# A change to a kernel

A Trainium2 kernel in Tile for eight cores. Each change is traced through the code before it is run; then its result is given, and at the end why.

## The inputs

From the reference program:

~~~python
D_MODEL = 1024
BATCH = 1
SEQ = 256
DEPTH = 2
EPS = 1e-6
ROPE_THETA = 10000.0
BLOCK = 128
MLA_HEADS = 4
MLA_Q_RANK = 256
MLA_KV_RANK = 128
MLA_NOPE = 128
MLA_ROPE = 64
MLA_V = 128
MLA_QK = MLA_NOPE + MLA_ROPE
MLA_WIDTH = MLA_HEADS * MLA_V
SWA_HEADS = 8
SWA_KV_HEADS = 2
SWA_HEAD_DIM = 64
WINDOW = 128
SWA_WIDTH = SWA_HEADS * SWA_HEAD_DIM
MIX_WIDTH = MLA_WIDTH + SWA_WIDTH
IN_SPLITS = (MLA_Q_RANK, MLA_KV_RANK, MLA_ROPE,
             SWA_HEADS * SWA_HEAD_DIM, SWA_KV_HEADS * SWA_HEAD_DIM, SWA_KV_HEADS * SWA_HEAD_DIM)
IN_COLS = sum(IN_SPLITS)
D_FF = 2816
kernel_name = "hybrid_mla_swa_sink_macaron"
_drawn_inputs = setup_float32
def setup_float32(seed: int = 0) -> dict:
    key = jax.random.key(0)
    ks = iter(jax.random.split(key, 32))
    def w(shape, fan_in):
        return jax.random.normal(next(ks), shape, jnp.float32) * (fan_in ** -0.5)
    def gain(shape):
        return 1.0 + 0.02 * jax.random.normal(next(ks), shape, jnp.float32)
    L = DEPTH
    return {
        "x": jax.random.normal(next(ks), (BATCH, SEQ, D_MODEL), jnp.float32),
        "ffn1_norm": gain((L, D_MODEL)),
        "ffn1_w_gate": w((L, D_MODEL, D_FF), D_MODEL),
        "ffn1_w_up": w((L, D_MODEL, D_FF), D_MODEL),
        "ffn1_w_down": w((L, D_FF, D_MODEL), D_FF),
        "mix_norm": gain((L, D_MODEL)),
        "w_in": w((L, D_MODEL, IN_COLS), D_MODEL),
        "mla_q_a_norm": gain((L, MLA_Q_RANK)),
        "mla_w_q_b": w((L, MLA_Q_RANK, MLA_HEADS * MLA_QK), MLA_Q_RANK),
        "mla_kv_a_norm": gain((L, MLA_KV_RANK)),
        "mla_w_kv_b": w((L, MLA_KV_RANK, MLA_HEADS * (MLA_NOPE + MLA_V)), MLA_KV_RANK),
        "mla_q_norm": gain((L, MLA_QK)),
        "mla_k_norm": gain((L, MLA_QK)),
        "swa_q_norm": gain((L, SWA_HEAD_DIM)),
        "swa_k_norm": gain((L, SWA_HEAD_DIM)),
        "swa_sinks": 0.5 * jax.random.normal(next(ks), (L, SWA_HEADS), jnp.float32),
        "mla_out_norm": gain((L, MLA_WIDTH)),
        "swa_out_norm": gain((L, SWA_WIDTH)),
        "w_o": w((L, MIX_WIDTH, D_MODEL), MIX_WIDTH),
        "ffn2_norm": gain((L, D_MODEL)),
        "ffn2_w_gate": w((L, D_MODEL, D_FF), D_MODEL),
        "ffn2_w_up": w((L, D_MODEL, D_FF), D_MODEL),
        "ffn2_w_down": w((L, D_FF, D_MODEL), D_FF),
    }
def setup_float32(seed=0):
    import zlib
    import numpy as np
    out = dict(_drawn_inputs(seed))
    spreads = {}
    factors = {'ffn1_norm': 4.358,
     'mla_q_a_norm': 6.119,
     'mla_kv_a_norm': 3.104,
     'mla_q_norm': 6.181,
     'mla_k_norm': 6.209,
     'swa_q_norm': 6.41,
     'swa_k_norm': 6.016,
     'swa_sinks': 30.481,
     'mla_out_norm': 11.49,
     'swa_out_norm': 11.419,
     'ffn2_norm': 7.879}
    for name, (base, spread) in spreads.items():
        noise = np.random.default_rng([zlib.crc32(name.encode()), seed]).standard_normal(out[name].shape)
        drawn = base * np.exp(spread * noise) if base else spread * noise
        out[name] = __import__('jax').numpy.asarray(drawn.astype(out[name].dtype))
    for name, factor in factors.items():
        out[name] = (out[name] * factor).astype(out[name].dtype)
    return out
def setup_inputs():
    return {k: jnp.asarray(v).astype(jnp.bfloat16) for k, v in setup_float32(0).items()}
~~~

## The kernel

This version passes the check below.

~~~python
import numpy as np
import ml_dtypes
from concourse import mybir
import concourse.bass as bass
BF = mybir.dt.bfloat16
F16 = mybir.dt.float16
F32 = mybir.dt.float32
ALU = mybir.AluOpType
ACTF = mybir.ActivationFunctionType
AXX = mybir.AxisListType.X
CORES = ("core_a", "core_b", "hbm")
EPS = 1e-6
FT = (128, 128, 96)
def input_shard_spec():
    return {
        "ffn1_w_gate": (None, None, CORES),
        "ffn1_w_up": (None, None, CORES),
        "ffn1_w_down": (None, CORES, None),
        "ffn2_w_gate": (None, None, CORES),
        "ffn2_w_up": (None, None, CORES),
        "ffn2_w_down": (None, CORES, None),
        "mla_w_q_b": (None, None, ("core_a", "core_b")),
        "mla_w_kv_b": (None, None, ("core_a", "core_b")),
        "swa_sinks": (None, CORES),
    }
def _consts():
    p = np.arange(128)
    ident = np.eye(128, dtype=np.float32)
    neg = np.float32(-1e30)
    prev = np.where(p[None, :] > p[:, None], 0.0, neg)
    diag = np.where(p[None, :] <= p[:, None], 0.0, neg)
    fold = np.zeros((128, 128), np.float32)
    for i in range(64):
        for a in (i, i + 64):
            for b in (i, i + 64):
                fold[a, b] = 1.0
    blk = np.zeros((128, 128), np.float32)
    blk[:64, :64] = 1.0
    blk[64:, 64:] = 1.0
    cb = np.concatenate([ident, prev, diag, fold, blk], 1).astype(ml_dtypes.bfloat16)
    pos = np.arange(256, dtype=np.float32)
    inv = (1.0 / (np.float32(10000.0) ** (np.arange(0, 64, 2, dtype=np.float32) / 64))).astype(np.float32)
    ang = (pos[:, None] * inv[None, :]).astype(np.float32)
    cos, sin = np.cos(ang).T, np.sin(ang).T
    trig = np.concatenate([cos, cos, -sin, sin], 0).astype(np.float32)
    return cb, np.ascontiguousarray(trig)
def kernel(tc, ins, outs):
    nc = tc.nc
    out = outs[0]
    V, S, T, G = nc.vector, nc.scalar, nc.tensor, nc.gpsimd
    cb_np, trig_np = _consts()
    cb_d = nc.inline_tensor(cb_np, name="cst_bf")
    trig_d = nc.inline_tensor(trig_np, name="cst_trig")
    pid = nc.sync.partition_id()
    S.preload_act_table_set("natural_log_exp_and_others")
    with (
        tc.sbuf_pool(name="w", bufs=1) as wp,
        tc.sbuf_pool(name="wk", bufs=2) as wk,
        tc.psum_pool(name="pa", bufs=4) as pa,
        tc.psum_pool(name="pd", bufs=2) as pd,
        tc.psum_pool(name="ps", bufs=2) as ps,
    ):
        NR = 72
        rows = wp.tile([NR, 128], BF, name="rows")
        V.memset(rows[:], 0.0)
        xt = [wp.tile([128, 1024], BF, name=f"xt{b}") for b in range(2)]
        cb = wp.tile([128, 640], BF, name="cb")
        rows0 = wp.tile([8, 128], BF, name="rows0")
        nc.scalar.dma_start(out=rows0[:], in_=ins["ffn1_norm"][0].rearrange("(a p) -> a p", p=128))
        nc.sync.dma_start(out=xt[0][:], in_=ins["x"][0, 0:128, :])
        nc.scalar.dma_start(out=cb[:], in_=cb_d[:, :])
        ident, maskp, foldm, blkm = cb[:, 0:128], cb[:, 128:384], cb[:, 384:512], cb[:, 512:640]
        rows2 = wp.tile([16, 128], BF, name="rows2")
        sk = wp.tile([1, 2], BF, name="sk")
        trig = wp.tile([128, 256], F32, name="trig")
        def load_rows():
            def ld(r, n, ap, c0=0, c1=128):
                nc.sync.dma_start(out=rows[r:r + n, c0:c1], in_=ap)
            ld(0, 16, ins["ffn1_norm"][:, :].rearrange("l (a p) -> (l a) p", p=128))
            ld(16, 16, ins["mix_norm"][:, :].rearrange("l (a p) -> (l a) p", p=128))
            ld(32, 16, ins["ffn2_norm"][:, :].rearrange("l (a p) -> (l a) p", p=128))
            ld(48, 4, ins["mla_q_a_norm"][:, :].rearrange("l (a p) -> (l a) p", p=128))
            ld(52, 2, ins["mla_kv_a_norm"][:, :])
            ld(54, 2, ins["mla_q_norm"][:, 0:128])
            ld(56, 2, ins["mla_k_norm"][:, 0:128])
            for r0, nm, o in ((64, "mla_q_norm", 128), (66, "mla_k_norm", 128), (68, "swa_q_norm", 0), (70, "swa_k_norm", 0)):
                ld(r0, 2, ins[nm][:, o:o + 64], 0, 64)
            V.tensor_copy(rows[64:72, 64:96], rows[64:72, 32:64])
            V.tensor_copy(rows[64:72, 96:128], rows[64:72, 0:32])
            nc.sync.dma_start(out=trig[:], in_=trig_d[:, :])
            nc.sync.dma_start(out=rows2[:, 0:64], in_=ins["mla_out_norm"][:, :].rearrange("l (a p) -> (l a) p", p=64))
            nc.sync.dma_start(out=rows2[:, 64:128], in_=ins["swa_out_norm"][:, :].rearrange("l (a p) -> (l a) p", p=64))
            nc.sync.dma_start(out=sk[:], in_=ins["swa_sinks"][:, :].rearrange("l o -> o l"))
        xo = wp.tile([32, 1024], BF, name="xo")
        WG, WU, WD = {}, {}, {}
        pending = []
        def fetch(behind=None, us=2.6):
            while pending and us >= pending[0][0]:
                t, fn = pending.pop(0)
                us -= t
                d = fn()
                if behind is not None:
                    tc.add_manual_dep(
                        d.ins, behind.ins.name,
                        mybir.DependencyInfo(mybir.DependencyClass.Sync, mybir.DependencyReason.DATA),
                        reason="weights queue behind the exchange")
        def piece(us, out_, in_, post=None):
            def go():
                d = nc.sync.dma_start(out=out_, in_=in_)
                if post is not None:
                    post()
                return d
            pending.append((us, go))
        def load_ffn(l, w, first=False):
            nm = f"ffn{w}"
            for D, k in ((WG, "gate"), (WU, "up")):
                t = wp.tile([128, 8, 384], BF, name=f"W{k}{l}{w}", tag=f"W{k}", bufs=2)
                G.memset(t[:, :, 352:384], 0.0)
                src = ins[f"{nm}_w_{k}"][l].rearrange("(a p) f -> p a f", p=128)
                D[l, w] = t
                if first:
                    nc.sync.dma_start(out=t[:, :, 0:352], in_=src)
                    if k == "gate":
                        nc.sync.dma_start(out=xt[1][:], in_=ins["x"][0, 128:256, :])
                else:
                    for a in (0, 4):
                        piece(1.1, t[:, a:a + 4, 0:352], src[:, a:a + 4])
            t = wp.tile([128, 3, 1024], BF, name=f"Wd{l}{w}", tag="Wd", bufs=2)
            src = ins[f"{nm}_w_down"][l]
            if first:
                nc.sync.dma_start(out=t[:, 0:2, :], in_=src[0:256, :].rearrange("(a p) d -> p a d", p=128))
                nc.sync.dma_start(out=t[0:96, 2, :], in_=src[256:352, :])
            else:
                for a in range(3):
                    P = FT[a]
                    piece(0.8, t[0:P, a, :], src[128 * a:128 * a + P, :])
            WD[l, w] = t
        WIN, WQB, WKV, WO = {}, {}, {}, {}
        def load_mix(l):
            q = wp.tile([128, 2, 256], BF, name=f"WQB{l}")
            kv = wp.tile([128, 192], BF, name=f"WKV{l}")
            WQB[l], WKV[l] = q, kv
            if l == 0:
                WQB[l] = wp.tile([128, 2, 256], F32, name="WQB32")
                WKV[l] = wp.tile([128, 192], F32, name="WKV32")
            def qpost():
                G.tensor_copy(q[:, :, 192:224], q[:, :, 160:192])
                G.tensor_copy(q[:, :, 224:256], q[:, :, 128:160])
                if l == 0:
                    G.tensor_copy(WQB[l][:], q[:])
            def kvpost():
                if l == 0:
                    G.tensor_copy(WKV[l][:], kv[:])
            w = wp.tile([128, 8, 832], BF, name=f"WIN{l}", tag="WIN")
            src = ins["w_in"][l].rearrange("(a p) f -> p a f", p=128)
            def swap(o):
                def go():
                    G.tensor_copy(w[:, :, o + 64:o + 96], w[:, :, o + 32:o + 64])
                    G.tensor_copy(w[:, :, o + 96:o + 128], w[:, :, o:o + 32])
                return go
            piece(0.73, w[:, :, 448:512], src[:, :, bass.ds(pid * 64 + 448, 64)], swap(448))
            piece(0.73, w[:, :, 576:640], src[:, :, bass.ds((pid // 4) * 64 + 960, 64)], swap(576))
            piece(0.73, w[:, :, 704:768], src[:, :, 384:448], swap(704))
            for a in (0, 4):
                piece(1.2, w[:, a:a + 4, 0:384], src[:, a:a + 4, 0:384])
            piece(0.73, w[:, :, 384:448], src[:, :, bass.ds((pid // 4) * 64 + 1088, 64)])
            piece(0.55, q[:, :, 0:192], ins["mla_w_q_b"][l].rearrange("(a p) f -> p a f", p=128), qpost)
            piece(0.18, kv[:, 0:128], ins["mla_w_kv_b"][l][:, 0:128])
            piece(0.09, kv[:, 128:192], ins["mla_w_kv_b"][l][:, bass.ds((pid % 2) * 64 + 128, 64)], kvpost)
            WIN[l] = w
            o = wp.tile([128, 8, 1024], BF, name=f"WO{l}", tag="WO")
            for r in (0, 4):
                for b in (0, 1):
                    piece(1.57, o[64 * b:64 * b + 64, r:r + 4], ins["w_o"][l][512 * b:512 * b + 512, :].rearrange("(r p) d -> p r d", p=64)[:, r:r + 4])
            WO[l] = o
        load_ffn(0, 1, True)
        for h in range(2):
            nc.sync.dma_start(out=xo[16 * h:16 * h + 16, :], in_=ins["x"][0, bass.ds(pid * 16 + 128 * h, 16), :])
        load_rows()
        load_mix(0)
        load_ffn(0, 2)
        fetch(None, 10.0)
        def const(nm, dt, val=None, src=None):
            t = wp.tile([128, 128], dt, name=nm)
            if src is None:
                V.memset(t[:], val)
            else:
                V.tensor_copy(t[:], src)
            return t[:]
        ones = const("ones", BF, 1.0)
        ones16 = const("ones16", F16, 1.0)
        halves16 = const("halves16", F16, 0.5)
        ident16 = const("ident16", F16, src=ident)
        blk16 = const("blk16", F16, src=blkm)
        fold = {0: const("fold32", F32, src=foldm), 1: const("fold16", F16, src=foldm)}
        epst = wp.tile([128, 1], F32, name="epst")
        V.memset(epst[:], EPS)
        def rsq(o, i, scale=1.0, bias=None):
            if bias is None:
                S.activation(o, i, ACTF.Ln, scale=scale)
            else:
                S.activation(o, i, ACTF.Ln, scale=scale, bias=bias)
            S.activation(o, o, ACTF.Exp, scale=-0.5)
        SQ = 1.0 / 16
        SS = 256.0
        g0ps = ps.tile([128, 8], BF, name="g0ps", tag="s")
        T.transpose(g0ps[:], rows0[:], ident[0:8, 0:8])
        gc0 = wp.tile([128, 8], F32, name="gc0")
        V.tensor_copy(gc0[:], g0ps[:])
        def bc(ap, n):
            return ap.unsqueeze(2).to_broadcast([128, ap.shape[1], n])
        XT, R0 = {}, {}
        def prelude(b):
            tp = pa.tile([128, 8, 128], BF, name="tp", tag="a")
            for dt in range(8):
                T.transpose(tp[:, dt, :], xt[b][:, 128 * dt:128 * dt + 128], ident)
            X0 = wp.tile([128, 2, 8, 128], BF, name=f"XT{b}")
            xg0 = wk.tile([128, 8, 128], F32, name="xg0", tag="big", bufs=1)
            for c in (slice(0, 4), slice(4, 8)):
                V.tensor_tensor(xg0[:, c], tp[:, c], bc(gc0[:, c], 128), ALU.mult)
                S.activation(X0[:, 0, c], xg0[:, c], ACTF.Copy)
                V.tensor_tensor(X0[:, 1, c], xg0[:, c], X0[:, 0, c], ALU.subtract)
            sq = wk.tile([128, 8, 128], BF, name="sq0", tag="Y")
            S.activation(sq[:], tp[:], ACTF.Square)
            XT[b] = X0
            return sq
        def prelude_r(b, sq):
            mp = ps.tile([128, 128], F32, name="mp0", tag="s")
            for dt in range(8):
                T.matmul(mp[:], ones, sq[:, dt, :], start=(dt == 0), stop=(dt == 7))
            r0 = wp.tile([128, 128], F32, name=f"r0_{b}")
            rsq(r0[:], mp[:], 1.0 / 1024, epst[:])
            R0[b] = r0
        X = {}
        gc = wp.tile([128, NR], F32, name="gc")
        gout = wp.tile([128, 16], F32, name="gout")
        sink = wp.tile([128, 2], F32, name="sink")
        nsink = wp.tile([128, 2], F32, name="nsink")
        gqk = wp.tile([128, 2], F32, name="gqk")
        def prelude2():
            gps = ps.tile([128, NR], BF, name="gps", tag="s")
            T.transpose(gps[:], rows[:], ident[0:NR, 0:NR])
            V.tensor_copy(gc[:], gps[:])
            xop = ps.tile([128, 8, 32], BF, name="xop", tag="s")
            for dt in range(8):
                T.transpose(xop[:, dt, :], xo[:, 128 * dt:128 * dt + 128], ident[0:32, 0:32])
            for h in range(2):
                X[h] = wp.tile([128, 8, 16], F32, name=f"X0_{h}")
                V.tensor_copy(X[h][:], xop[:, :, 16 * h:16 * h + 16])
            g2ps = ps.tile([128, 16], BF, name="g2ps", tag="s")
            T.transpose(g2ps[:], rows2[:], ident[0:16, 0:16])
            V.tensor_copy(gout[:], g2ps[:])
            skp = ps.tile([128, 2], F32, name="skp", tag="s")
            T.matmul(skp[:], ones[0:1, :], sk[:], start=True, stop=True)
            V.tensor_copy(sink[:], skp[:])
            V.tensor_scalar(nsink[:], sink[:], -1.0, None, ALU.mult)
            V.scalar_tensor_tensor(gqk[:], gc[:, 54:56], 192.0 ** -0.5, gc[:, 56:58], ALU.mult, ALU.mult)
        TR, TQ = {}, {}
        def tables(l, V, hs=(0, 1)):
            if l not in TR:
                TR[l] = wp.tile([128, 2, 3, 128], F32, name=f"TR{l}", tag="TR")
                TQ[l] = wp.tile([128, 2, 2, 128], F32, name=f"TQ{l}", tag="TQ")
            tr, tq = TR[l], TQ[l]
            for h in hs:
                tg = trig[:, 128 * h:128 * h + 128]
                V.tensor_scalar(tr[:, h, 0, :], tg, gc[:, 68 + l:69 + l], 0.125, ALU.mult, ALU.mult)
                V.tensor_scalar(tr[:, h, 1, :], tg, gc[:, 70 + l:71 + l], None, ALU.mult)
                V.tensor_scalar(tr[:, h, 2, :], tg, gc[:, 66 + l:67 + l], None, ALU.mult)
                V.tensor_copy(tq[:, h, 0, :], gqk[:, l:l + 1].to_broadcast([128, 128]))
                V.tensor_scalar(tq[:, h, 1, :], tg, gc[:, 64 + l:65 + l], 192.0 ** -0.5, ALU.mult, ALU.mult)
        stages = [(l, s) for l in range(2) for s in ("f1", "mx", "f2")]
        RS, AGX = {}, {}
        for (l, s) in stages:
            for h in range(2):
                k = (l, s, h)
                RS[k] = wp.tile([128, 8, 16 if s == "mx" else 128], F32 if (l, s) == (0, "f1") else F16, name=f"RS{l}{s}{h}")
                if (l, s) == stages[-1]:
                    AGX[k] = wp.tile([128, 1024], BF, name=f"AGX{l}{s}{h}")
                elif (l, s) == stages[0]:
                    AGX[k] = wp.tile([128, 8, 2, 8, 16], F16, name=f"AGX{l}{s}{h}")
                else:
                    AGX[k] = wp.tile([128, 8, 1, 8, 16], F16, name=f"AGX{l}{s}{h}")
        shared = [t[:] for d in (RS, AGX) for t in d.values()]
        with tc.collective(replica_groups=[list(range(8))], shared_outs=shared, sems=24) as cc:
            sems = iter(cc.sems)
            def a2a(dst, src):
                sem = next(sems)
                cc.remote_dma_broadcast_einops(dst, src, remote_sem=sem, rearrange="R p S f -> S p R f")
                cc.wait_inc(sem, 16, acquire=[dst])
            def ag(dst, src, pat="R p f -> S p R f"):
                sem = next(sems)
                cc.remote_dma_broadcast_einops(dst, src, remote_sem=sem, repeat=pat)
                cc.wait_inc(sem, 16, acquire=[dst])
            def ffn_up(l, w, h, xins, rB):
                g = pa.tile([128, 384], F32, name="g", tag="a")
                u = pa.tile([128, 384], F32, name="u", tag="a")
                nq = len(xins(0))
                def up(dst, W):
                    for t in range(3):
                        for dt in range(8):
                            xs = xins(dt)
                            for j, xx in enumerate(xs):
                                T.matmul(dst[:, 128 * t:128 * t + 128], W[:, dt, 128 * t:128 * t + 128], xx,
                                         start=(dt == 0 and j == 0), stop=(dt == 7 and j == len(xs) - 1))
                        if t < 2:
                            yield (0.53 * nq, 0.0)
                yield from up(g, WG[l, w])
                yield (0.53 * nq, 0.0)
                if rB is None and (l, w) == (0, 1):
                    prelude_r(h, SQ0[h])
                    rB = R0[h][:]
                r3 = None if rB is None else rB.unsqueeze(1).to_broadcast([128, 3, 128])
                def v3(t):
                    return t[:].rearrange("p (t n) -> p t n", t=3)
                gs = wk.tile([128, 384], F32, name="gs")
                th = wk.tile([128, 384], F32, name="th")
                if rB is not None:
                    V.tensor_tensor(v3(gs), v3(g), r3, ALU.mult)
                    S.activation(th[:], gs[:], ACTF.Exp, scale=-1.0)
                else:
                    S.activation(th[:], g[:], ACTF.Exp, scale=-1.0)
                    V.tensor_scalar(gs[:], g[:], 1.0 / 16, None, ALU.mult)
                V.tensor_scalar(th[:], th[:], 1e18, None, ALU.min)
                yield from up(u, WU[l, w])
                S.activation(th[:], th[:], ACTF.Ln, bias=1.0)
                S.activation(th[:], th[:], ACTF.Exp, scale=-1.0)
                yield (0.53 * nq, 0.2)
                V.tensor_tensor(gs[:], gs[:], u[:], ALU.mult)
                if rB is not None:
                    V.tensor_tensor(v3(gs), v3(gs), r3, ALU.mult)
                    V.tensor_tensor(gs[:], gs[:], th[:], ALU.mult)
                    a = [wk.tile([128, 384], BF, name=f"ahl{j}") for j in range(2)]
                    S.activation(a[0][:], gs[:], ACTF.Copy)
                    V.tensor_tensor(a[1][:], gs[:], a[0][:], ALU.subtract)
                    yield (0.0, 2.8)
                    return a
                a = wk.tile([128, 384], F16, name="a")
                V.tensor_tensor(a[:], gs[:], th[:], ALU.mult)
                yield (0.0, 1.2)
                return [a]
            def ffn_down(l, w, h, aa):
                first = (l, w) == (0, 1)
                Y = wk.tile([128, 8, 8, 16], F32 if first else F16, name="Y1" if first else "Y", tag="big" if first else "Y", bufs=1 if first else 2)
                for half in range(2):
                    d = pd.tile([128, 4, 128], F32, name="d", tag="d")
                    for j in range(4):
                        dt = 4 * half + j
                        for t in range(3):
                            P = FT[t]
                            for q, a in enumerate(aa):
                                T.matmul(d[:, j, :], WD[l, w][0:P, t, 128 * dt:128 * dt + 128], a[0:P, 128 * t:128 * t + 128],
                                         start=(t == 0 and q == 0), stop=(t == 2 and q == len(aa) - 1))
                    ov = Y[:, :, 4 * half:4 * half + 4, :].rearrange("p s d j -> p d s j")
                    iv = d[:].rearrange("p d (s j) -> p d s j", j=16)
                    yield (0.8 * len(aa), 0.0)
                    if half == 0:
                        S.activation(ov, iv, ACTF.Copy)
                    else:
                        last = V.tensor_copy(ov, iv)
                a2a(RS[l, f"f{w}", h][:], Y[:].rearrange("p s d j -> p s (d j)"))
                fetch(last)
            def ffn_sum(l, w, h):
                r = RS[l, f"f{w}", h]
                if (l, w) == (0, 1):
                    p = wk.tile([128, 128], F32, name="psum1", bufs=1)
                    V.tensor_reduce(p[:], r[:].rearrange("p r f -> p f r"), AXX, ALU.add)
                    yield (0.0, 1.2)
                    return p
                p = ps.tile([128, 128], F32, name="sum", tag="s")
                for R in range(8):
                    T.matmul(p[:], ident16, r[:, R, :], start=(R == 0), stop=(R == 7))
                yield (0.53, 0.1)
                return p
            def resid(k, p, c, gcol):
                l, s, h = k
                pv = p[:].rearrange("p (d j) -> p d j", j=16)
                xn = wk.tile([128, 8, 16], F32, name=f"xn{h}")
                V.scalar_tensor_tensor(xn[:], pv, c, X[h][:], ALU.mult, ALU.add)
                X[h] = xn
                if gcol is None:
                    xs = wk.tile([128, 8, 16], BF, name="xs")
                    V.tensor_copy(xs[:], xn[:])
                    tp = pa.tile([16, 8, 128], BF, name="tpo", tag="a")
                    for dt in range(8):
                        T.transpose(tp[:, dt, :], xs[:, dt, :], ident)
                    ob = wk.tile([16, 8, 128], BF, name="ob", tag="Y")
                    S.activation(ob[:, 0:4, :], tp[:, 0:4, :], ACTF.Copy)
                    V.tensor_copy(ob[:, 4:8, :], tp[:, 4:8, :])
                    ag(AGX[k][:], ob[:].rearrange("p a n -> p (a n)"), "R j f -> S (R j) f")
                    nc.sync.dma_start(out=out[0, 128 * h:128 * h + 128, :], in_=AGX[k][:])
                    return
                sq = wk.tile([128, 8, 16], BF, name="sq")
                S.activation(sq[:], xn[:], ACTF.Square)
                xg = wk.tile([128, 8, 16], F32, name="xg")
                V.tensor_tensor(xg[:], xn[:], bc(gc[:, gcol:gcol + 8], 16), ALU.mult)
                yield (0.0, 0.9)
                mp = ps.tile([128, 16], F32, name="mp", tag="s")
                for dt in range(8):
                    T.matmul(mp[:], ones, sq[:, dt, :], start=(dt == 0), stop=(dt == 7))
                yield (0.2, 0.1)
                r = wk.tile([128, 16], F32, name="r")
                rsq(r[:], mp[:], 1.0 / 1024, epst[:])
                rb = r[:].unsqueeze(1).to_broadcast([128, 8, 16])
                if (l, s) == (0, "f1"):
                    V.tensor_tensor(xg[:], xg[:], rb, ALU.mult)
                    hs = wk.tile([128, 2, 8, 16], F16, name="hs2")
                    V.tensor_copy(hs[:, 0], xg[:])
                    last = V.tensor_tensor(hs[:, 1], xg[:], hs[:, 0], ALU.subtract)
                    ag(AGX[k][:].rearrange("p r q d j -> p r (q d j)"), hs[:].rearrange("p q d j -> p (q d j)"))
                else:
                    hs = wk.tile([128, 8, 16], F16, name="hs")
                    last = V.tensor_tensor(hs[:], xg[:], rb, ALU.mult)
                    ag(AGX[k][:].rearrange("p r q d j -> p r (q d j)"), hs[:].rearrange("p d j -> p (d j)"))
                fetch(last)
            KN, KR, KS, VM, VS = {}, {}, {}, {}, {}
            for l in range(2):
                D = F32 if l == 0 else F16
                KN[l] = wp.tile([128, 256], D, name=f"KN{l}")
                KR[l] = wp.tile([128, 256], D, name=f"KR{l}")
                KS[l] = wp.tile([128, 256], D, name=f"KS{l}")
                for h in range(2):
                    VM[l, h] = wp.tile([128, 64], F16, name=f"VM{l}{h}")
                    VS[l, h] = wp.tile([128, 64], F16, name=f"VS{l}{h}")
            def mix_attn(l, h):
                D = F32 if l == 0 else F16
                sx = str(l)
                xg = AGX[l, "f1", h]
                nx = 2 if l == 0 else 1
                W = WIN[l]
                hs = slice(128 * h, 128 * h + 128)
                def proj(dst, o):
                    for dt in range(8):
                        for q in range(nx):
                            T.matmul(dst, W[:, dt, o:o + 128], xg[:, :, q, dt, :], start=(dt == 0 and q == 0), stop=(dt == 7 and q == nx - 1))
                c1 = 0.53 * nx
                a0 = pa.tile([128, 384], F32, name="a0", tag="a")
                a1 = pa.tile([128, 512], F32, name="a1p", tag="a")
                for i, o in ((2, 256), (0, 0), (1, 128)):
                    proj(a0[:, 128 * i:128 * i + 128], o)
                    yield (c1, 0.0)
                sqc = wk.tile([128, 384], F16, name="sqc")
                S.activation(sqc[:], a0[:], ACTF.Square, scale=SQ)
                cq = wk.tile([128, 2, 128], D, name="cq" + sx, tag="cq")
                V.tensor_scalar(cq[:, 0, :], a0[:, 0:128], gc[:, 48 + 2 * l:49 + 2 * l], None, ALU.mult)
                V.tensor_scalar(cq[:, 1, :], a0[:, 128:256], gc[:, 49 + 2 * l:50 + 2 * l], None, ALU.mult)
                proj(a1[:, 0:128], 448)
                yield (c1, 0.0)
                s2 = ps.tile([128, 256], F32, name="s2", tag="s")
                T.matmul(s2[:, 128:256], ones16, sqc[:, 256:384], start=True, stop=True)
                for i in range(2):
                    T.matmul(s2[:, 0:128], ones16, sqc[:, 128 * i:128 * i + 128], start=(i == 0), stop=(i == 1))
                ru = wk.tile([128, 128], F32, name="ru")
                rsq(ru[:], s2[:, 128:256], SS / 128, epst[:])
                tq = wk.tile([128, 128], F32, name="tq")
                V.tensor_scalar(tq[:], s2[:, 0:128], EPS / 256, EPS * EPS / SS, ALU.mult, ALU.add)
                proj(a1[:, 128:256], 576)
                yield (c1 + 0.2, 0.0)
                ckv = wk.tile([128, 128], D, name="ckv" + sx, tag="ckv")
                V.scalar_tensor_tensor(ckv[:], a0[:, 256:384], gc[:, 52 + l:53 + l], ru[:], ALU.mult, ALU.mult)
                b0 = pa.tile([128, 448], F32, name="b0", tag="a")
                for i in range(2):
                    for k in range(2):
                        T.matmul(b0[:, 128 * i:128 * i + 128], WQB[l][:, k, 128 * i:128 * i + 128], cq[:, k, :], start=(k == 0), stop=(k == 1))
                yield (0.3 if l else 1.05, 0.0)
                sq2 = wk.tile([128, 384], F16, name="sq2")
                S.activation(sq2[:, 0:256], b0[:, 0:256], ACTF.Square, scale=SQ)
                qt = wk.tile([128, 2, 128], F32, name="qt")
                V.tensor_tensor(qt[:].rearrange("p a n -> p (a n)"), b0[:, 0:256], TQ[l][:, h].rearrange("p a n -> p (a n)"), ALU.mult)
                proj(a1[:, 256:384], 704)
                T.matmul(b0[:, 256:384], WKV[l][:, 0:128], ckv[:], start=True, stop=True)
                T.matmul(b0[:, 384:448], ckv[:], WKV[l][:, 128:192], start=True, stop=True)
                yield (c1 + (0.15 if l else 0.5), 0.0)
                sqs = wk.tile([128, 384], F16, name="sqs")
                S.activation(sqs[:], a1[:, 0:384], ACTF.Square, scale=SQ)
                S.activation(sq2[:, 256:384], b0[:, 256:384], ACTF.Square, scale=SQ)
                rp = wk.tile([128, 384], D, name="rp" + sx, tag="rp")
                V.tensor_tensor(rp[:], a1[:, 0:384], TR[l][:, h].rearrange("p a n -> p (a n)"), ALU.mult)
                s3 = ps.tile([128, 512], F32, name="s3", tag="s")
                T.matmul(s3[:, 0:128], ones16, sq2[:, 0:128], start=True, stop=False)
                T.matmul(s3[:, 0:128], halves16, sq2[:, 128:256], start=False, stop=True)
                proj(a1[:, 384:512], 384)
                yield (c1 + 0.13, 0.2)
                rq_ = wk.tile([128, 128], F32, name="rq_")
                V.scalar_tensor_tensor(rq_[:], s3[:, 0:128], 1.0 / 192, tq[:], ALU.mult, ALU.add)
                T.matmul(s3[:, 256:512], halves16, sqs[:, 0:256], start=True, stop=True)
                T.matmul(s3[:, 128:256], ones16, sq2[:, 256:384], start=True, stop=False)
                T.matmul(s3[:, 128:256], halves16, sqs[:, 256:384], start=False, stop=True)
                fo = pd.tile([128, 256], F32, name="fo", tag="d")
                T.matmul(fo[:], fold[l], rp[:, 128:384], start=True, stop=True)
                rqk = wk.tile([128, 384], F32, name="rqk")
                rsq(rq_[:], rq_[:], SS)
                S.activation(rqk[:, 0:128], s3[:, 128:256], ACTF.Ln, scale=SS / 192, bias=epst[:])
                S.activation(rqk[:, 128:384], s3[:, 256:512], ACTF.Ln, scale=SS / 64, bias=epst[:])
                S.activation(rqk[:], rqk[:], ACTF.Exp, scale=-0.5)
                S.activation(VM[l, h][:], b0[:, 384:448], ACTF.Copy)
                vt = wk.tile([64, 128], F16, name="vt")
                V.tensor_copy(vt[:], a1[0:64, 384:512])
                qf = wk.tile([128, 2, 128], D, name="qf" + sx, tag="qf")
                V.tensor_tensor(qf[:], qt[:], rq_[:].unsqueeze(1).to_broadcast([128, 2, 128]), ALU.mult)
                V.tensor_tensor(KN[l][:, hs], b0[:, 256:384], rqk[:, 0:128], ALU.mult)
                V.tensor_tensor(KR[l][:, hs], fo[:, 128:256], rqk[:, 0:128], ALU.mult)
                qsw = wk.tile([128, 128], D, name="qsw" + sx, tag="qsw")
                G.tensor_tensor(qsw[:], rp[:, 0:128], rqk[:, 128:256], ALU.mult)
                V.tensor_tensor(KS[l][:, hs], fo[:, 0:128], rqk[:, 256:384], ALU.mult)
                yield (0.4 if l else 0.8, 2.4)
                nk = 128 * (h + 1)
                sc = pa.tile([128, 2, 256], F32, name="sc", tag="a")
                T.matmul(sc[:, 0, 0:nk], qf[:, 0, :], KN[l][:, 0:nk], start=True, stop=False)
                T.matmul(sc[:, 0, 0:nk], qf[:, 1, :], KR[l][:, 0:nk], start=False, stop=False)
                T.matmul(sc[:, 0, nk - 128:nk], ident, maskp[:, 128:256], start=False, stop=True)
                T.matmul(sc[:, 1, 0:nk], qsw[:], KS[l][:, 0:nk], start=True, stop=False)
                T.matmul(sc[:, 1, 0:nk], ident, maskp[:, 256 - nk:256], start=False, stop=True)
                vtp = ps.tile([128, 64], F16, name="vtp", tag="s")
                T.transpose(vtp[:], vt[:], ident16[0:64, 0:64])
                yield (0.35 * (h + 1) if l else 0.9 * (h + 1), 0.2)
                nm = wk.tile([128, 2], F32, name="nm")
                V.tensor_reduce(nm[:], sc[:, :, 0:nk], AXX, ALU.max, negate=True)
                V.tensor_tensor(nm[:, 1:2], nm[:, 1:2], nsink[:, l:l + 1], ALU.min)
                V.tensor_copy(VS[l, h][:], vtp[:])
                p = wk.tile([128, 2, 256], F16, name="p")
                sm = wk.tile([128, 3], F32, name="sm")
                S.activation(p[:, 0, 0:nk], sc[:, 0, 0:nk], ACTF.Exp, bias=nm[:, 0:1], accum_out=sm[:, 0:1])
                S.activation(p[:, 1, 0:nk], sc[:, 1, 0:nk], ACTF.Exp, bias=nm[:, 1:2], accum_out=sm[:, 1:2])
                S.activation(sm[:, 2:3], sink[:, l:l + 1], ACTF.Exp, bias=nm[:, 1:2])
                V.tensor_tensor(sm[:, 1:2], sm[:, 1:2], sm[:, 2:3], ALU.add)
                rs = wk.tile([128, 2], F32, name="rs")
                V.reciprocal(rs[:], sm[:, 0:2])
                for i in range(2):
                    V.tensor_scalar(p[:, i, 0:nk], p[:, i, 0:nk], rs[:, i:i + 1], None, ALU.mult)
                yield (0.0, 2.5)
                pt = ps.tile([128, 2, 2, 128], F16, name="pt", tag="s")
                for i in range(2):
                    for kb in range(h + 1):
                        T.transpose(pt[:, i, kb, :], p[:, i, 128 * kb:128 * kb + 128], ident16)
                pT = wk.tile([128, 2, 2, 128], F16, name="pT")
                S.activation(pT[:, 0, 0:h + 1], pt[:, 0, 0:h + 1], ACTF.Copy)
                V.tensor_copy(pT[:, 1, 0:h + 1], pt[:, 1, 0:h + 1])
                yield (0.27 * (h + 1), 0.6)
                av = ps.tile([128, 128], F32, name="av", tag="s")
                for i, VV in ((0, VM), (1, VS)):
                    for kb in range(h + 1):
                        T.matmul(av[64 * i:64 * i + 64, :], VV[l, kb][:], pT[:, i, kb, :], start=(kb == 0), stop=(kb == h))
                o = wk.tile([128, 8, 16], F16, name="o")
                last = S.activation(o[:].rearrange("p r j -> p (r j)"), av[:], ACTF.Copy)
                a2a(RS[l, "mx", h][:], o[:])
                fetch(last, 3.2)
                yield (0.27 * (h + 1), 2.6)
            def mix_out(l, h):
                r = RS[l, "mx", h]
                sq = wk.tile([128, 8, 16], F16, name="sqo")
                S.activation(sq[:], r[:], ACTF.Square, scale=SQ)
                og = wk.tile([128, 8, 16], F32, name="og", tag="xg")
                V.tensor_tensor(og[:], r[:], bc(gout[:, 8 * l:8 * l + 8], 16), ALU.mult)
                so = ps.tile([128, 16], F32, name="so", tag="s")
                for R in range(8):
                    T.matmul(so[:], blk16, sq[:, R, :], start=(R == 0), stop=(R == 7))
                ro = wk.tile([128, 16], F32, name="ro")
                rsq(ro[:], so[:], SS / 512, epst[:])
                yield (0.3, 0.7)
                mixed = wk.tile([128, 8, 16], F16, name="mixed")
                V.tensor_tensor(mixed[:], og[:], ro[:].unsqueeze(1).to_broadcast([128, 8, 16]), ALU.mult)
                po = pd.tile([128, 128], F32, name="po", tag="d")
                for dt in range(8):
                    for R in range(8):
                        T.matmul(po[:, 16 * dt:16 * dt + 16], WO[l][:, R, 128 * dt:128 * dt + 128], mixed[:, R, :], start=(R == 0), stop=(R == 7))
                    if dt == 3:
                        yield (1.0, 0.3)
                yield (1.0, 0.2)
                return po
            def ffn_in(l, w, h):
                if (l, w) == (0, 1):
                    return (lambda dt: [XT[h][:, 0, dt, :], XT[h][:, 1, dt, :]]), None
                t = AGX[(l, "mx", h) if w == 2 else (l - 1, "f2", h)]
                return (lambda dt: [t[:, :, 0, dt, :]]), None
            SQ0 = {}
            def chain(h):
                SQ0[h] = prelude(h)
                yield (0.9, 2.0)
                if h == 1:
                    prelude2()
                    tables(0, G)
                for l in range(2):
                    xin, rB = ffn_in(l, 1, h)
                    a = yield from ffn_up(l, 1, h, xin, rB)
                    yield from ffn_down(l, 1, h, a)
                    if (l, h) == (0, 1):
                        load_ffn(1, 1)
                    yield (0.0, 4.0) if l == 0 else (0.0, 3.2)
                    p = yield from ffn_sum(l, 1, h)
                    yield from resid((l, "f1", h), p, 0.5 if l == 0 else 8.0, 16 + 8 * l)
                    yield (0.0, 4.0 if l == 0 else 3.2)
                    yield from mix_attn(l, h)
                    p = yield from mix_out(l, h)
                    yield from resid((l, "mx", h), p, 1.0, 32 + 8 * l)
                    if (l, h) == (0, 1):
                        load_mix(1)
                    yield (0.0, 3.2)
                    xin, rB = ffn_in(l, 2, h)
                    a = yield from ffn_up(l, 2, h, xin, rB)
                    if l == 0 and h == 1:
                        tables(1, V, (0,))
                    yield from ffn_down(l, 2, h, a)
                    if l == 0 and h == 1:
                        load_ffn(1, 2)
                        tables(1, V, (1,))
                    yield (0.0, 3.2)
                    p = yield from ffn_sum(l, 2, h)
                    yield from resid((l, "f2", h), p, 8.0, 8 if l == 0 else None)
                    yield (0.0, 3.2)
            gens, ready, pe = [chain(0), chain(1)], [0.0, 0.5], 0.0
            live = [True, True]
            E = mybir.EngineType
            with tc.manual_schedule(engines={E.PE, E.DVE, E.Activation}):
                while any(live):
                    h = min((i for i in range(2) if live[i]), key=lambda i: ready[i])
                    try:
                        c = next(gens[h])
                    except StopIteration:
                        live[h] = False
                        continue
                    if c[0]:
                        pe = max(pe, ready[h]) + c[0]
                        ready[h] = pe + c[1]
                    else:
                        ready[h] += c[1]
~~~

## The check

Each version is built for the chip and then run in the instruction-level simulator with its race detector on. The run must end, and the outputs must be finite and agree with the reference within bounds. A version can fail by a data race, a semaphore race, a deadlock, NaN or inf, wrong values, a read of memory that it has not written, or a refusal by the build. The simulator fills memory that was never written with NaN and refuses most reads of bytes that still belong to an earlier tile. Tile gives a tile its slot at its first write; tiles of one tag take their slots in the order in which the code first writes them, while other ready work may be reordered; a deadlock over slots is found when the kernel is built. The race detector takes semaphore waits and drains, with what follows from them, as order. Queue order serves between TensorE's matmuls and transposes, except in the row-tile case below; on another engine it does not order a compute instruction's write after an earlier compute instruction's read, whatever the distance. It also counts as data races, when nothing orders them, two engines on one PSUM bank and 32-partition quadrant, reads included; two matmuls from different row tiles of one tiling mode into one bank and quadrant; and two Pool instructions in which different Q7 cores both read or both write the same 16 partitions, the cores being counted from each operand's start partition. A wait on an engine's compute instruction covers its earlier compute instructions. Most reads of SBUF or PSUM bytes last written under another tensor's name are refused, padding included.

## Change 1, to the kernel above

~~~diff
--- before.py
+++ after.py
@@ -68,7 +68,7 @@
         rows0 = wp.tile([8, 128], BF, name="rows0")
         nc.scalar.dma_start(out=rows0[:], in_=ins["ffn1_norm"][0].rearrange("(a p) -> a p", p=128))
         nc.sync.dma_start(out=xt[0][:], in_=ins["x"][0, 0:128, :])
-        nc.scalar.dma_start(out=cb[:], in_=cb_d[:, :])
+        nc.sync.dma_start(out=cb[:, 0:128], in_=cb_d[:, 0:128])
         ident, maskp, foldm, blkm = cb[:, 0:128], cb[:, 128:384], cb[:, 384:512], cb[:, 512:640]
         rows2 = wp.tile([16, 128], BF, name="rows2")
         sk = wp.tile([1, 2], BF, name="sk")
@@ -122,6 +122,7 @@
                     nc.sync.dma_start(out=t[:, :, 0:352], in_=src)
                     if k == "gate":
                         nc.sync.dma_start(out=xt[1][:], in_=ins["x"][0, 128:256, :])
+                        nc.sync.dma_start(out=cb[:, 128:640], in_=cb_d[:, 128:640])
                 else:
                     for a in (0, 4):
                         piece(1.1, t[:, a:a + 4, 0:352], src[:, a:a + 4])
@@ -190,9 +191,6 @@
         ones = const("ones", BF, 1.0)
         ones16 = const("ones16", F16, 1.0)
         halves16 = const("halves16", F16, 0.5)
-        ident16 = const("ident16", F16, src=ident)
-        blk16 = const("blk16", F16, src=blkm)
-        fold = {0: const("fold32", F32, src=foldm), 1: const("fold16", F16, src=foldm)}
         epst = wp.tile([128, 1], F32, name="epst")
         V.memset(epst[:], EPS)
         def rsq(o, i, scale=1.0, bias=None):
@@ -203,6 +201,9 @@
             S.activation(o, o, ACTF.Exp, scale=-0.5)
         SQ = 1.0 / 16
         SS = 256.0
+        warm = ps.tile([128, 128], F32, name="warm", tag="s")
+        for _ in range(34):
+            T.matmul(warm[:], ones, ones, start=True, stop=True)
         g0ps = ps.tile([128, 8], BF, name="g0ps", tag="s")
         T.transpose(g0ps[:], rows0[:], ident[0:8, 0:8])
         gc0 = wp.tile([128, 8], F32, name="gc0")
@@ -237,7 +238,12 @@
         sink = wp.tile([128, 2], F32, name="sink")
         nsink = wp.tile([128, 2], F32, name="nsink")
         gqk = wp.tile([128, 2], F32, name="gqk")
+        ident16 = wp.tile([128, 128], F16, name="ident16")[:]
+        blk16 = wp.tile([128, 128], F16, name="blk16")[:]
+        fold = {0: wp.tile([128, 128], F32, name="fold32")[:], 1: wp.tile([128, 128], F16, name="fold16")[:]}
         def prelude2():
+            for t, c in ((ident16, ident), (blk16, blkm), (fold[0], foldm), (fold[1], foldm)):
+                V.tensor_copy(t, c)
             gps = ps.tile([128, NR], BF, name="gps", tag="s")
             T.transpose(gps[:], rows[:], ident[0:NR, 0:NR])
             V.tensor_copy(gc[:], gps[:])
@@ -576,13 +582,13 @@
             def chain(h):
                 SQ0[h] = prelude(h)
                 yield (0.9, 2.0)
-                if h == 1:
-                    prelude2()
-                    tables(0, G)
                 for l in range(2):
                     xin, rB = ffn_in(l, 1, h)
                     a = yield from ffn_up(l, 1, h, xin, rB)
                     yield from ffn_down(l, 1, h, a)
+                    if (l, h) == (0, 0):
+                        prelude2()
+                        tables(0, G)
                     if (l, h) == (0, 1):
                         load_ffn(1, 1)
                     yield (0.0, 4.0) if l == 0 else (0.0, 3.2)
@@ -607,12 +613,12 @@
                     p = yield from ffn_sum(l, 2, h)
                     yield from resid((l, "f2", h), p, 8.0, 8 if l == 0 else None)
                     yield (0.0, 3.2)
-            gens, ready, pe = [chain(0), chain(1)], [0.0, 0.5], 0.0
+            gens, ready, pe = [chain(0), chain(1)], [0.0, 3.0], 0.0
             live = [True, True]
             E = mybir.EngineType
             with tc.manual_schedule(engines={E.PE, E.DVE, E.Activation}):
                 while any(live):
-                    h = min((i for i in range(2) if live[i]), key=lambda i: ready[i])
+                    h = min((i for i in range(2) if live[i]), key=lambda i: (max(ready[i], pe), i))
                     try:
                         c = next(gens[h])
                     except StopIteration:
~~~

### Trace

1. The diff, hunk by hunk.
 - `cb` (SBUF, [128,640] BF) is loaded in two pieces on the sync queue: columns 0:128 early, 128:640 inside `load_ffn(0,1,True)`.
 - `ident16`, `blk16` and `fold` leave `const`; they are allocated later and copied in `prelude2`.
 - `warm` (PSUM, pool `ps`, tag "s", bufs 2) gets 34 matmuls of `ones`.
 - `prelude2` and `tables(0, G)` move from chain 1's start to after chain 0's first `ffn_down`.
 - `ready` becomes `[0.0, 3.0]`, and the key becomes `(max(ready[i], pe), i)`. This alters the emission order of everything in the chains, `fetch` calls included.

2. Is `cb` written before each read? `ident` lies in 0:128, `maskp`, `foldm` and `blkm` in 128:640. Both DMAs are emitted before the chains, and the two writes are disjoint. Tile places the waits. Closed.

3. `warm`: `ones` comes from `V.memset` above; the output is 512 bytes per partition in one bank, each matmul has `start=True`, and nobody reads it. `g0ps` takes the other slot. Closed.

4. Are `gc`, `X[h]`, `ident16` and the tables written before use? That needs the loop by hand, with times (pe, r0, r1).
 - h0 prelude: pe 0.9, r0 2.9. The keys are 2.9 against 3.0, so h0 again: pe 3.96, r0 3.96.
 - Key 1 is also 3.96, and the tie goes to h0. h0 keeps running through 5.02, 6.08, 7.14, 8.20, to 9.26 with r0 9.46.
 - h1 prelude: pe 10.16, r1 12.16. h0 forms `ahl`, r0 12.26. h1 does one `up` block, pe 13.22. h0 does `ffn_down` at 14.82 and 16.42, then `prelude2`.
 - h1 is still in `ffn_up`, so its first `resid` follows. All names are set in time. Closed.

5. Slots. "big" (bufs 1) sees xg0(0), xg0(1), Y1(0), Y1(1), each begun after the preceding one's last access is emitted. `psum1` (bufs 1) is read by h0's `resid` before h1's reduce. In `ps`, each chain holds at most one tile over a yield; in `pa` at most two, against 4; in `pd` one. No slot cycle appears.

6. Are the weight pieces emitted before their use? `fetch` issues pieces only at its call, and unused budget is lost. `fetch(None, 10.0)` takes 9.28 of `load_mix(0)`; two WO pieces remain, then `load_ffn(0,2)`. h0's `ffn_down` and `resid` issue one WO piece each. h1's `ffn_down` issues gate, h1's `resid` up, h0's mix the three down pieces. Layer 0 is covered.

7. `load_ffn(1,1)` (4×1.1 + 3×0.8) is next. h0 `resid` mx issues gate; h1 mix (3.2) issues up and one down; h0 `ffn_down(0,2,0)` issues two downs near 65.5. Pending is now empty. h0's `resid` f2 ends near 70.55 and its `fetch` finds nothing. h1's `resid` mx ends near 71.65, also fetches nothing, and only then calls `load_mix(1)`. The gap of 1.1 is clear of rounding. With r0 73.75 and r1 74.85, the question is whether the later fetches suffice.

8. From here, in order of emission:
 - h0 runs `ffn_up(1,1,0)` from 73.75; h1 gets blocks at 76.93 and after. At 80.12 h0 ends `ffn_down(1,1,0)`: fetch A, three pieces of 0.73.
 - h1 ends `ffn_down(0,2,1)` near 85.24: fetch B, two of 1.2; then `load_ffn(1,2)` is appended and both halves of `tables(1, V, ...)` are done.
 - h0 `resid` f1 near 85.74: fetch C, 0.73 + 0.55 + 0.18 + 0.09 = 1.55; 1.05 is left, below 1.57.
 - h0 enters `mix_attn(1,0)` at 88.97 with WIN, WQB, WKV and TR all emitted.
 - h1 `resid` f2 near 93.8: fetch D, one WO. h0's mix: fetch E (3.2), two WO.
 - h0 does the first segment of `mix_out(1,0)` at 103.41, which reads no WO; h1 then ends `ffn_down(1,1,1)`: fetch F, the fourth WO, and the remaining 1.03 is below 1.1. h0's WO matmuls follow at 104.41. WO closes, narrowly.

9. `load_ffn(1,2)` then has all of 6.8 pending.
 - h0 `resid` mx at 108.11: fetch G, gate 2×1.1, 0.4 left. r0 111.31.
 - h1 `resid` f1 at 108.54: fetch H, up 2×1.1; 0.4 is left, below 0.8. r1 111.74.
 - Pending: the three WD pieces, `piece(0.8, t[0:P, a, :], ...)`.
 - h0 `ffn_up(1,2,0)`: 111.84, 112.37, 112.90, 113.43, 113.96, 114.49 with r0 114.69. Ties keep h0 ahead of h1.
 - h1 mix(1,1) block 1 at 115.02. h0 forms `a`, r0 115.89. h1 blocks 2 and 3 bring pe to 115.55 and 116.08. The tie goes to h0.
 - h0 `ffn_down(1,2,0)` emits `T.matmul(d[:, j, :], WD[l, w][0:P, t, ...])`.
 The next fetch in either chain is h1's `fetch(last, 3.2)` at the end of `mix_attn(1,1)`, some eight yields away, or the one at the end of this very `ffn_down`. None of WD(1,2)'s three DMAs has been emitted.

10. Does the old order show the same shortage, which would refute the count? With the key `ready[i]` and start `[0.0, 0.5]`, the chains alternate. h1 reaches `load_mix(1)` near 69.8, while h0 is still in `ffn_up(0,2,0)`. Fetches at h0's `ffn_down(0,2,0)` and `resid` f2 then both work on `load_mix(1)`. That is two fetches more than now, so WD(1,2) is out in time. The count agrees with the passing version.

11. What follows: `WD[1, 2]` exists as a Python tile, so there is no KeyError. Its memory has no write before the matmul in emission order; Tile builds read-after-write edges from earlier accesses and finds none here. The DMA traced later becomes a write after the read. The matmul therefore reads a tile not yet written, whose "Wd" slot last held another tile's weights (bufs 2). How the builder words a read of a tile without a slot is not in the printed lines.

12. Ranking: the `cb`, `warm` and `prelude2` edits close, as do the slots. The fault in step 9 is fixed at trace time by the Python loop and does not depend on timing at run time. The forecast is a read of unwritten memory in `ffn_down(1,2,0)`; a build refusal or cycle over the slot is the lesser alternative.

Verdict before the run: it reads memory that it has not written, or goes out of bounds (chance of passing: 6 in 100).

### Result

The version read memory that it had not written, or went out of bounds.

~~~text
concourse.bass_interp.WorkerFailure: Worker process crashed during simulation: 1 (exit code 1), 2 (exit code 1), 3 (exit code 1), 4 (exit code 1), 5 (exit code 1), 6 (exit code 1), 7 (exit code 1), 8 (exit code 1)
Worker 1 raised RuntimeError: Attempt to read data for sbuf tensor Wd12_1768 (id: 202) accessed memory that's potentially conflicting with
- Wd02_165 (line 129, id: 26)
(The other workers' errors are in this exception's `raised`, and on stderr.)
~~~

## Trying a fix

Step 9 found this. `Wd12_1768` (id 202) is `WD[1, 2]`, read by `ffn_down(1,2,0)` before its three pieces leave `pending`; the bytes still belong to `Wd02_165` (line 129, id 26), the tile that last held its slot of tag "Wd". The new key and `ready` brought that order; the pieces need issuing before that read.

~~~diff
--- before.py
+++ after.py
@@ -602,4 +602,6 @@
                         load_mix(1)
                     yield (0.0, 3.2)
+                    if l == 1:
+                        fetch(None, 10.0)
                     xin, rB = ffn_in(l, 2, h)
                     a = yield from ffn_up(l, 2, h, xin, rB)
~~~

Chain 0 reaches the new call at 111.31, after `load_ffn(1, 2)`, with 2.4 of pieces left; a budget of 10.0 takes them all, and even 4.6. The slot's last reader, `ffn_down(0,2,1)`, is emitted near 85.24, so no slot cycle appears. Chain 1 finds the list empty. No tile is added. The remaining risk is a race or wrong values that the crash hid, which the moved prelude could bring; that seems small. Chance of passing: 88 in 100.

The patched version passed the check.

The run confirms that no unwritten byte is read and no race is reported; the patched version was not run on a chip. The patch cures the fault: the three down pieces are emitted before `ffn_down(1,2,0)` is traced. It gives up their queueing behind an exchange, since `fetch(None, 10.0)` adds no manual dependency. `mix_attn(1,0)` and `mix_out(1,0)` still rest on the budget count, and a like call before each would secure them.

## Why change 1 failed

The deciding rule is in the code: a piece not popped is a DMA not yet emitted, and a read traced before any write of its tile gives Tile no write to make it wait for. Before the change only the emission order protected these lines.

A chip would multiply by whatever the slot holds, with nothing to wait for its own load: wrong values, by the code; not run.

The trace in hindsight. The forecast was right, by the real cause. Step 9 decided it, and the passing run of the patched version, which emits those pieces earlier, agrees.

Step 5's counts hold: `a0` is last read by `ckv`, before `b0` is first written, so no chain holds more than two `pa` tiles over a yield. Step 9's "some eight yields" is nine by the code of `mix_attn`; nothing turns on it.

The message settles step 11's doubt over wording: the build went through and the simulator refused the read. Step 10's rough replay of the old order was never tabulated in full; the first kernel's pass agrees with it.

To carry over. When weight DMAs are emitted from a budgeted queue at calls inside interleaved generators, a change to the interleaving needs a recount that every piece is emitted before the first matmul that reads its tile.
